# Hybrid layer of windowed attention and gated linear recurrence with layer norms

A Trainium2 kernel in raw Bass for eight cores, and a series of changes to it. Each change is traced through the code, then its result is given.

Each of eight cores handles one batch element in two passes of 1024 tokens, the first of which also takes 16 meta tokens. A pass builds or loads transposed normalized activations in `HT`, then runs rotary windowed attention with meta tokens and sinks, a convolution with a gated recurrence, gated merging into `MX`, and an output projection with residual and layer norm. The kernel is written for explicit engine queues: `P.op` and `P.dma` record which bytes of SBUF and PSUM each instruction reads and writes, and insert semaphore waits for earlier readers and writers, same-engine ones included except on PE. Most weights stream through the four-slot ring `wz` on the pool queue, most other transfers use the sp queue, and eight PSUM banks are handed out by `next_z` and `next_s` or named directly. Many buffers share bytes at different phases, so the order in which the Python code emits instructions decides what each buffer holds.

## The inputs

The reference program's inputs, by name, type and shape, before any split over the cores:

~~~text
x: float32 [8, 2048, 2048]
meta_tokens: float32 [16, 2048]
ln_emb_g: float32 [2048]
ln_emb_b: float32 [2048]
w_in: float32 [1, 2048, 12800]
b_in: float32 [1, 12800]
conv_w: float32 [1, 4, 2048]
conv_b: float32 [1, 2048]
w_ra: float32 [1, 8, 256, 256]
b_ra: float32 [1, 2048]
w_ri: float32 [1, 8, 256, 256]
b_ri: float32 [1, 2048]
lru_lambda: float32 [1, 2048]
sinks: float32 [1, 32]
w_rnn_out: float32 [1, 2048, 2048]
w_attn_out: float32 [1, 2048, 2048]
w_o: float32 [1, 2048, 2048]
b_o: float32 [1, 2048]
ln_g: float32 [1, 2048]
ln_b: float32 [1, 2048]
~~~

## The kernel

This version passes the check below.

~~~python
import contextlib
import numpy as np
import ml_dtypes
import concourse.bass as bass
import concourse.mybir as mybir
from concourse.bass_utils import run_bass_kernel_spmd
F32 = mybir.dt.float32
BF16 = mybir.dt.bfloat16
AF = mybir.ActivationFunctionType
ALU = mybir.AluOpType
D = 2048
SEQ = 2048
NMETA = 16
NT = 1024
OFF_GR, OFF_Q, OFF_K, OFF_V, OFF_GA, OFF_G = 2048, 4096, 6144, 6400, 6656, 8704
D_IN = 12800
LN_EPS = 1e-5
ALPHA = 2.0 ** 0.25
ENGS = ("pe", "act", "dve", "pool", "sp")
SBUF_BYTES = 229376
RING = 4
class Space:
    def __init__(self, nbytes):
        self.n = nbytes // 4
        self.wsem = np.full((4, self.n), -1, np.int16)
        self.wval = np.zeros((4, self.n), np.int32)
        self.rd = {}
    def reader(self, s):
        if s not in self.rd:
            self.rd[s] = np.zeros((4, self.n), np.int32)
        return self.rd[s]
class Prog:
    def __init__(self, nc):
        self.nc = nc
        self.q = {e: [] for e in ENGS}
        self.cnt = {e: 0 for e in ENGS}
        self.seen = {e: {} for e in ENGS}
        self.ids = {}
        self.names = []
        self.total = {}
        self.space = {"S": Space(SBUF_BYTES), "P": Space(16384)}
        self.base = {}
        self.cache = {}
        self.keyw = {}
        self.keyr = {}
        for e in ENGS:
            self.sem(e)
    def sem(self, name):
        if name not in self.ids:
            self.ids[name] = len(self.names)
            self.names.append(name)
        return self.ids[name]
    def place(self, name, space, off):
        self.base[name] = (space, off)
    def runs(self, ap):
        t = ap.tensor.name
        key = (t, ap.offset, ap.ap, ap.dtype)
        if key in self.cache:
            return self.cache[key]
        space, base = self.base[t]
        esz = 2 if ap.dtype == BF16 else 4
        dims = [tuple(d) for d in ap.ap]
        row = dims[0][0]
        p0, off = ap.offset // row, ap.offset % row
        q0, q1 = p0 // 32, (p0 + dims[0][1] - 1) // 32 + 1
        free = [(s, c) for s, c in dims[1:] if s != 0 and c > 1]
        size = 1
        while free and free[-1][0] == size:
            size *= free.pop()[1]
        starts = [off]
        for s, c in free:
            starts = [x + s * i for x in starts for i in range(c)]
        out = []
        for x in starts:
            out.append(((base + x * esz) // 4, (base + (x + size) * esz + 3) // 4))
        r = (space, slice(q0, q1), out)
        self.cache[key] = r
        return r
    def need(self, eng, s, v, waits):
        if v <= 0 or (s == self.ids["pe"] and eng == "pe"):
            return
        if self.seen[eng].get(s, 0) >= v:
            return
        waits[s] = max(waits.get(s, 0), v)
    def deps(self, eng, reads, writes, keys_r=(), keys_w=()):
        waits = {}
        for ap in list(reads) + list(writes):
            space, qs, rr = self.runs(ap)
            sp = self.space[space]
            for a, b in rr:
                sem = sp.wsem[qs, a:b]
                lo, hi = int(sem.min()), int(sem.max())
                if hi < 0:
                    continue
                val = sp.wval[qs, a:b]
                if lo == hi:
                    self.need(eng, lo, int(val.max()), waits)
                else:
                    for s in np.unique(sem):
                        if s >= 0:
                            self.need(eng, int(s), int(val[sem == s].max()), waits)
        for ap in writes:
            space, qs, rr = self.runs(ap)
            for s, arr in self.space[space].rd.items():
                for a, b in rr:
                    self.need(eng, s, int(arr[qs, a:b].max()), waits)
        for k in keys_r:
            for s, v in self.keyw.get(k, {}).items():
                self.need(eng, s, v, waits)
        for k in keys_w:
            for src in (self.keyw, self.keyr):
                for s, v in src.get(k, {}).items():
                    self.need(eng, s, v, waits)
        for s, v in waits.items():
            self.seen[eng][s] = v
            self.q[eng].append(("wait", s, v))
    def commit(self, s, v, reads, writes, keys_r=(), keys_w=()):
        for ap in reads:
            space, qs, rr = self.runs(ap)
            arr = self.space[space].reader(s)
            for a, b in rr:
                arr[qs, a:b] = v
        for ap in writes:
            space, qs, rr = self.runs(ap)
            sp = self.space[space]
            for a, b in rr:
                sp.wsem[qs, a:b] = s
                sp.wval[qs, a:b] = v
                for arr in sp.rd.values():
                    arr[qs, a:b] = 0
        for k in keys_r:
            self.keyr.setdefault(k, {})[s] = v
        for k in keys_w:
            self.keyw[k] = {s: v}
            self.keyr[k] = {}
    def op(self, eng, fn, reads=(), writes=(), signal=True):
        self.deps(eng, reads, writes)
        s = self.ids[eng]
        self.commit(s, self.cnt[eng] + 1, reads, writes)
        if signal:
            self.cnt[eng] += 1
            self.q[eng].append(("op", fn, s, 1))
        else:
            self.q[eng].append(("op", fn, None, 0))
    def raw(self, eng, fn):
        self.q[eng].append(("op", fn, None, 0))
    def dma(self, queue, sem, parts):
        s = self.sem(sem)
        if self.total.get(s, 0) > 0:
            w = {}
            self.need(queue, s, self.total[s], w)
            for k, v in w.items():
                self.seen[queue][k] = v
                self.q[queue].append(("wait", k, v))
        for fn, r, w, kr, kw in parts:
            self.deps(queue, r, w, kr, kw)
            self.q[queue].append(("op", fn, s, 16))
        self.total[s] = self.total.get(s, 0) + 16 * len(parts)
        for fn, r, w, kr, kw in parts:
            self.commit(s, self.total[s], r, w, kr, kw)
    def finish(self):
        for e in ENGS:
            waits = {}
            for o in ENGS:
                if o != e:
                    self.need(e, self.ids[o], self.cnt[o], waits)
            for s, v in self.total.items():
                self.need(e, s, v, waits)
            for s, v in waits.items():
                self.q[e].append(("wait", s, v))
    def emit(self):
        nc = self.nc
        with contextlib.ExitStack() as st:
            sems = [st.enter_context(nc.semaphore("sem_" + n)) for n in self.names]
            block = st.enter_context(nc.Block())
            def replay(e, name):
                for item in self.q[name]:
                    if item[0] == "wait":
                        e.wait_ge(sems[item[1]], item[2])
                    else:
                        _, fn, s, inc = item
                        ins = fn(e)
                        if s is not None:
                            ins.then_inc(sems[s], inc)
            @block.tensor
            def _(e):
                replay(e, "pe")
            @block.scalar
            def _(e):
                replay(e, "act")
            @block.vector
            def _(e):
                replay(e, "dve")
            @block.gpsimd
            def _(e):
                replay(e, "pool")
            @block.sync
            def _(e):
                replay(e, "sp")
BASE, END = 20608, 229368
def build_program():
    nc = bass.Bass("TRN2", target_bir_lowering=False)
    P = Prog(nc)
    def din(name, shape, dt=F32):
        return nc.dram_tensor(name, list(shape), dt, kind="ExternalInput").ap()
    x_d = din("x", [SEQ, D])
    meta_d = din("meta", [NMETA, D])
    w_in_d = din("w_in", [98, 128, 16, 128])
    w_v_d = din("w_v", [128, 16, 256])
    w_g_d = din("w_g", [8, 128, 2, 2, 256])
    w_rnn_d = din("w_rnn_out", [16, 128, 16, 128])
    w_att_d = din("w_attn_out", [16, 128, 16, 128])
    w_o_d = din("w_o", [4, 128, 16, 512])
    cst_d = din("cst", [128, 516])
    ge_d = din("ge_bc", [128, D])
    be_d = din("be_bc", [128, D])
    bo_d = din("bo_bc", [128, D])
    lg_d = din("lg_bc", [128, D])
    lb_d = din("lb_bc", [128, D])
    cos_d = din("cos_t", [128, NMETA + SEQ])
    sin_d = din("sin_t", [128, NMETA + SEQ])
    sink_d = din("sink_rows", [8, 512])
    cb_d = din("cst_b", [128, 384 + 512], BF16)
    out_d = nc.dram_tensor("out", [SEQ, D], F32, kind="ExternalOutput").ap()
    r_d = nc.dram_tensor("r_s", [SEQ, D], F32, kind="Internal").ap()
    ht_d = nc.dram_tensor("ht_s", [128, 16, NT], BF16, kind="Internal").ap()
    sbuf_t = nc.alloc_sbuf_tensor_at("s_all", [128, (END - BASE) // 4], F32, offset=BASE)
    sbuf = sbuf_t[:]
    P.place(sbuf.tensor.name, "S", BASE)
    def sb(name, shape, dt, off):
        n = int(np.prod(shape)) * (2 if dt == BF16 else 4)
        assert BASE <= off and off + n <= END and off % 32 == 0, (name, off, n, END - off - n)
        w0, cnt = (off - BASE) // 4, int(np.prod(shape))
        v = sbuf[:, w0:w0 + (n + 3) // 4]
        if dt == BF16:
            v = v.bitcast(BF16)
        v = v[:, 0:cnt]
        if len(shape) == 2:
            v = v.rearrange("p (a b) -> p a b", a=shape[0])
        elif len(shape) == 3:
            v = v.rearrange("p (a b c) -> p a b c", a=shape[0], b=shape[1])
        return v
    top = [BASE]
    def bump(name, shape, dt):
        n = int(np.prod(shape)) * (2 if dt == BF16 else 4)
        t = sb(name, shape, dt, top[0])
        top[0] += (n + 31) // 32 * 32
        return t
    cst = bump("cst", [516], F32)
    cstb = bump("cstb", [896], BF16)
    bin_c, convw, convb = cst[:, 0:100], cst[:, 100:164], cst[:, 164:180]
    hbra, hbri, lam, bv_bc = cst[:, 180:196], cst[:, 196:212], cst[:, 212:228], cst[:, 228:484]
    identb, mask_c, mask_p = cstb[:, 0:128], cstb[:, 128:256], cstb[:, 256:384]
    ON = cstb[:, 384:896].rearrange("p (a b) -> p a b", a=8)
    hbin_c = bump("hbin", [100], F32)
    cl, hcl = bump("cl", [16], F32), bump("hcl", [16], F32)
    eps_t, one_t = bump("eps", [1], F32), bump("one", [1], F32)
    ones = bump("ones", [64], BF16)
    halo = bump("halo", [16, 3], F32)
    hlast = bump("hlast", [16], F32)
    mv_all = bump("mv", [17, 2], F32)
    rs_all = bump("rs", [17], F32)
    stats = [bump(f"stats{i}", [4, 6], F32) for i in range(2)]
    sums = [bump(f"sums{i}", [4, 2], F32) for i in range(3)]
    sred = [bump(f"sred{i}", [2, 2], F32) for i in range(2)]
    smean = [bump(f"smean{i}", [4], F32) for i in range(2)]
    KTP = bump("ktp", [4, 128], BF16)
    VtP = bump("vtp", [4, 64], BF16)
    KM = bump("km", [4, 48], BF16)
    VM = bump("vm", [4, 2, 64], BF16)
    PM = [bump(f"pm{i}", [512], BF16) for i in range(2)]
    ring0 = top[0]
    wz = [bump(f"wz{i}", [16, 128], BF16) for i in range(4)]
    wv2 = [sb(f"wv{i}", [16, 256], BF16, ring0 + 8192 * i) for i in range(2)]
    wg = [bump(f"wg{i}", [2, 2, 256], BF16) for i in range(2)]
    stg = sb("stg", [16, 128], BF16, top[0] - 4096)
    HT0 = top[0]
    OG0 = HT0 + 33280
    AT0 = OG0 + 32768
    MX0 = AT0 + 32768
    F0 = MX0 + 32768
    F_BYTES = (END - F0) // 32 * 32
    FE = F0 + F_BYTES
    regs = [HT0, OG0]
    HT = [sb("ht0", [16, NMETA + NT], BF16, HT0), sb("ht1", [16, NT], BF16, OG0)]
    OG = [sb("og0", [16, NT], BF16, OG0), sb("og1", [16, NT], BF16, HT0)]
    AT = sb("at", [16, NT], BF16, AT0)
    MX = sb("mx", [16, NT], BF16, MX0)
    xb = [sb(f"xb{i}", [D], F32, AT0 + 8192 * i) for i in range(4)]
    Gt, Bt = sb("gt", [D], F32, OG0), sb("bt", [D], F32, OG0 + 8192)
    h16 = [sb(f"h16{i}", [D], BF16, OG0 + 16384 + 4096 * i) for i in range(3)]
    Qg = [sb("qg0", [4, NT], BF16, MX0), sb("qg1", [4, NT], BF16, MX0 + 24576)]
    cosT = sb("cos", [NMETA + NT], F32, MX0 + 8192)
    sinT = sb("sin", [NMETA + NT], F32, MX0 + 8192 + 4160)
    ab = [sb(f"ab{i}", [2, 512], BF16, MX0 + 16512 + 2048 * i) for i in range(2)]
    hTm = sb("htm", [16, 48], BF16, MX0 + 16512 + 4096)
    rt = [sb(f"rt{i}", [512], F32, F0 + 2048 * i) for i in range(4)]
    gz = [sb(f"gz{i}", [512], F32, F0 + 8192 + 4096 * i) for i in range(2)]
    gs = [sb(f"gs{i}", [512], F32, F0 + 8192 + 4096 * i + 2048) for i in range(2)]
    wv_f = sb("wvf", [16, 256], BF16, F0 + 8192)
    KT = sb("kt", [4, NT], BF16, F0 + 20800)
    Vt = sb("vt", [8, 4, 64], BF16, F0 + 28992)
    PT = [[sb(f"pt{i}{j}", [2, 512], BF16, F0 + 33088 + 4096 * i + 2048 * j) for j in range(2)] for i in range(2)]
    lt = sb("lt", [512], F32, F0 + 41280)
    ogt = sb("ogt", [512], F32, F0 + 16384)
    WX = NMETA + NT
    xr = sb("xr", [2, 3 + WX], F32, MX0)
    xc = sb("xc", [2, WX], F32, MX0 + 8352)
    xcb = sb("xcb", [2, WX], BF16, MX0 + 16672)
    s1b = [sb(f"s1{i}", [512], F32, MX0 + 20832 + 2048 * i) for i in range(2)]
    tr = [sb("tr0", [WX], F32, MX0 + 24928), sb("tr1", [WX], F32, F0)]
    ti = [sb(f"ti{i}", [WX], F32, F0 + 4160 * (1 + i)) for i in range(2)]
    a2 = sb("a2", [2, WX], F32, F0 + 4160 * 3)
    tA, tB = sb("ta", [NT], F32, FE - 8192), sb("tb", [NT], F32, FE - 4096)
    G2, B2 = sb("g2", [D], F32, F0), sb("b2", [D], F32, F0 + 8192)
    xj = [sb(f"xj{i}", [D], F32, F0 + 16384 + 8192 * i) for i in range(2)]
    hj = sb("hj", [D], BF16, F0 + 32768)
    wo01 = sb("wo01", [2, 16, 512], BF16, F0)
    wo23 = [sb(f"wo23{i}", [2, 16, 512], BF16, regs[i]) for i in range(2)]
    jk = [sb(f"jk{i}", [512], BF16, F0 + 32768 + 1024 * i) for i in range(2)]
    ry = [sb(f"ry{i}", [D], F32, AT0 + 8192 * i) for i in range(3)]
    LG, LB = sb("lg", [D], F32, AT0 + 24576), sb("lb", [D], F32, FE - 8192)
    BK = []
    for i in range(8):
        t = nc.alloc_psum_tensor(f"ps{i}", [128, 512], F32)
        P.place(t[:].tensor.name, "P", 2048 * i)
        BK.append(t[:])
    SETS = {"exp_and_others": (AF.Exp, AF.Tanh), "sqrt_and_others": (AF.Sqrt,), "natural_log_exp_and_others": (AF.Exp, AF.Ln)}
    loaded = [""]
    def table(name):
        if loaded[0] != name:
            loaded[0] = name
            P.raw("act", lambda e: e.preload_act_table_set(name))
    def act(out, in_, func, scale=None, bias=None, accum=None):
        kw = {}
        if func not in (AF.Identity, AF.Square) and func not in SETS.get(loaded[0], ()):
            table([n for n, fs in SETS.items() if func in fs][0])
        rd, wr = [in_], [out]
        if scale is not None:
            kw["scale"] = scale
            if not isinstance(scale, float):
                rd.append(scale)
        if bias is not None:
            kw["bias"] = bias
            rd.append(bias)
        if accum is not None:
            kw["accum_out"] = accum
            wr.append(accum)
        P.op("act", lambda e: e.activation(out=out, in_=in_, func=func, **kw), rd, wr)
    def tt(out, a, b, op):
        P.op("dve", lambda e: e.tensor_tensor(out=out, in0=a, in1=b, op=op), [a, b], [out])
    def ts(out, a, s1, s2, op0, op1=None):
        rd = [a] + [s for s in (s1, s2) if s is not None and not isinstance(s, float)]
        if op1 is None:
            P.op("dve", lambda e: e.tensor_scalar(out=out, in0=a, scalar1=s1, scalar2=None, op0=op0), rd, [out])
        else:
            P.op("dve", lambda e: e.tensor_scalar(out=out, in0=a, scalar1=s1, scalar2=s2, op0=op0, op1=op1), rd, [out])
    def stt(out, a, s, b, op0, op1):
        rd = [a, b] + ([] if isinstance(s, float) else [s])
        P.op("dve", lambda e: e.scalar_tensor_tensor(out=out, in0=a, scalar=s, in1=b, op0=op0, op1=op1), rd, [out])
    def copy(out, a):
        P.op("dve", lambda e: e.tensor_copy(out=out, in_=a), [a], [out])
    def recip(out, a):
        P.op("dve", lambda e: e.reciprocal(out=out, in_=a), [a], [out])
    def memset(out, v):
        P.op("dve", lambda e: e.memset(out, v), [], [out])
    def mm(out, lhsT, rhs, start, stop):
        P.op("pe", lambda e: e.matmul(out, lhsT=lhsT, rhs=rhs, start=start, stop=stop), [lhsT, rhs], [out], signal=stop)
    dctr = [0]
    def rsem():
        dctr[0] += 1
        return f"d{dctr[0] % 12}"
    def load(queue, sem, dst, src, kr=()):
        P.dma(queue, sem, [(lambda e: e.dma_start(out=dst, in_=src), [], [dst], kr, ())])
    def store(queue, sem, dst, src, kw=()):
        P.dma(queue, sem, [(lambda e: e.dma_start(out=dst, in_=src), [src], [], (), kw)])
    zpool = [[0, 1, 2]]
    zctr = [0]
    def next_z():
        zctr[0] += 1
        return BK[zpool[0][zctr[0] % len(zpool[0])]]
    sctr = [0]
    def next_s():
        sctr[0] += 1
        return BK[3 + sctr[0] % 3]
    wctr = [0]
    def wtile(src):
        i = wctr[0] % RING
        wctr[0] += 1
        load("pool", f"w{i}", wz[i][:], src)
        return wz[i]
    def wvtile():
        i = wctr[0] % RING
        assert i % 2 == 0
        wctr[0] += 2
        load("pool", f"w{i}", wv2[i // 2][:], w_v_d)
        return wv2[i // 2]
    TQ, TK, TGA, TGR, TMG = 32, 48, 50, 16, 66
    ONE_T = one_t[:]
    def sums_to_rstd(mean, var, rs):
        act(rs, var, AF.Sqrt, bias=eps_t[0:rs.ap[0][1], :])
        recip(rs, rs)
    def norm_stats(x, n, slot, st):
        for j in range(4):
            P.op("dve", lambda e, j=j: e.bn_stats(out=st[0:n, j, :], in_=x[0:n, j * 512:(j + 1) * 512]), [x[0:n, j * 512:(j + 1) * 512]], [st[0:n, j, :]])
        mvv = mv_all[0:n, slot, :]
        P.op("dve", lambda e: e.bn_aggr(out=mvv, in_=st[0:n].rearrange("p a b -> p (a b)")), [st[0:n]], [mvv])
        sums_to_rstd(mv_all[0:n, slot, 0:1], mv_all[0:n, slot, 1:2], rs_all[0:n, slot:slot + 1])
    def norm_h(x, n, slot, g, b, dst):
        stt(x[0:n, :], x[0:n, :], mv_all[0:n, slot, 0:1], g[0:n, :], ALU.subtract, ALU.mult)
        stt(dst[0:n, :], x[0:n, :], rs_all[0:n, slot:slot + 1], b[0:n, :], ALU.mult, ALU.add)
    def tr_group(bank, h, kc0, nk, n):
        v = bank.bitcast(BF16)
        for j in range(nk):
            o, s = v[:, j * n:(j + 1) * n], h[0:n, (kc0 + j) * 128:(kc0 + j + 1) * 128]
            idn = identb[0:n, 0:n]
            P.op("pe", lambda e, o=o, s=s, idn=idn: e.transpose(out=o, in_=s, identity=idn), [s, idn], [o], signal=(j == nk - 1))
        return v[:, 0:nk * n].rearrange("p (a b) -> p a b", a=nk)
    def do_pass(ps):
        OFF = NMETA if ps == 0 else 0
        hT, og = HT[ps], OG[ps]
        W = OFF + NT
        chunks = [(OFF, 512), (OFF + 512, 512)]
        chunks_m = ([(0, NMETA)] if ps == 0 else []) + chunks
        def z_mm(zb, w, cs, n, src=None):
            s = hT if src is None else src
            for kc in range(16):
                mm(zb[:, 0:n], w[:, kc, :], s[:, kc, cs:cs + n], kc == 0, kc == 15)
        att_q = []
        budget = [0.0]
        rate = [1.0]
        def pump():
            budget[0] += rate[0]
            while budget[0] >= 1.0:
                budget[0] -= 1.0
                if att_q:
                    att_q.pop(0)()
        abctr = [0]
        def rope(zA, zB, bA, bB, cs, n):
            i = abctr[0] % 2
            abctr[0] += 1
            d = ab[i]
            c, s = cosT[:, cs:cs + n], sinT[:, cs:cs + n]
            t1, t2, t3, t4 = [r[:, 0:n] for r in rt]
            stt(t1, zA[:, 0:n], bA, c, ALU.add, ALU.mult)
            stt(t4, zA[:, 0:n], bA, s, ALU.add, ALU.mult)
            stt(t2, zB[:, 0:n], bB, s, ALU.add, ALU.mult)
            stt(t3, zB[:, 0:n], bB, c, ALU.add, ALU.mult)
            tt(d[:, 0, 0:n], t1, t2, ALU.subtract)
            tt(d[:, 1, 0:n], t3, t4, ALU.add)
            return d
        def move(pairs):
            P.dma("sp", rsem(), [(lambda e, o=o, s=s: e.dma_start(out=o, in_=s), [s], [o], (), ()) for o, s in pairs])
        def k_out(d, cs, n):
            prs = []
            for kh in range(4):
                for A in range(2):
                    for half in range(2):
                        r0 = half * 64 + A * 32
                        src = d[kh * 32:kh * 32 + 32, A, 0:n]
                        if n == NMETA:
                            prs.append((KM[r0:r0 + 32, kh, half * 32:half * 32 + NMETA], src))
                        else:
                            prs.append((KT[r0:r0 + 32, kh, cs - OFF:cs - OFF + n], src))
            move(prs)
        def q_out(d, kh, p, cs, n):
            prs = []
            for hh in range(4):
                for A in range(2):
                    r0 = (hh % 2) * 64 + A * 32
                    prs.append((Qg[kh % 2][r0:r0 + 32, 2 * p + hh // 2, cs - OFF:cs - OFF + n], d[hh * 32:hh * 32 + 32, A, 0:n]))
            move(prs)
        def pair_chunk(wA, wB, cs, n, tA_, out):
            zA = next_z()
            z_mm(zA, wA, cs, n)
            pump()
            zB = next_z()
            z_mm(zB, wB, cs, n)
            pump()
            out(rope(zA, zB, bin_c[:, tA_:tA_ + 1], bin_c[:, tA_ + 1:tA_ + 2], cs, n), cs, n)
        def q_pair(kh, p):
            t0 = TQ + 4 * kh + 2 * p
            wA, wB = wtile(w_in_d[t0]), wtile(w_in_d[t0 + 1])
            def chunk(ci):
                cs, n = chunks[ci]
                pair_chunk(wA, wB, cs, n, t0, lambda d, cs, n: q_out(d, kh, p, cs, n))
            return chunk
        def k_tiles():
            wA, wB = wtile(w_in_d[TK]), wtile(w_in_d[TK + 1])
            def chunk(cs, n):
                pair_chunk(wA, wB, cs, n, TK, k_out)
            return chunk
        def v_block(wv, b):
            zb = next_z()
            for kc in range(16):
                mm(zb[:, 0:256], hT[:, kc, OFF + b * 128:OFF + b * 128 + 128], wv[:, kc, :], kc == 0, kc == 15)
            tt(Vt[:, b, :, :], zb[:, 0:256].rearrange("p (a b) -> p a b", a=4), bv_bc.rearrange("p (a b) -> p a b", a=4), ALU.add)
        def v_meta(wv):
            zb = next_z()
            for kc in range(16):
                mm(zb[0:48, 0:256], hTm[:, kc, :], wv[:, kc, :], kc == 0, kc == 15)
            for half in range(2):
                r0 = half * 32
                tt(VM[r0:r0 + 16, :, half, :], zb[r0:r0 + 16, 0:256].rearrange("p (a b) -> p a b", a=4), bv_bc[r0:r0 + 16].rearrange("p (a b) -> p a b", a=4), ALU.add)
        p0 = 0 if ps == 0 else NMETA + NT
        def rope_tables():
            load("sp", "cos", cosT[:, 0:W], cos_d[:, p0:p0 + W])
            load("sp", "sin", sinT[:, 0:W], sin_d[:, p0:p0 + W])
        zpool[0] = [0, 1, 2]
        if ps == 0:
            blocks = [(meta_d, NMETA, 0, 16)] + [(x_d[b * 128:b * 128 + 128, :], 128, NMETA + b * 128, b) for b in range(8)]
            def ld_x(bi):
                src, n, col0, slot = blocks[bi]
                load("sp", f"x{bi % 4}", xb[bi % 4][0:n, :], src)
            ld_x(0)
            load("sp", "cstb", cstb[:], cb_d)
            ld_x(1)
            load("sp", "gt", Gt[:], ge_d)
            load("sp", "bt", Bt[:], be_d)
            ld_x(2)
            ld_x(3)
            load("sp", "cst", cst[:], cst_d)
            memset(eps_t[:], LN_EPS)
            memset(one_t[:], 1.0)
            wv = wv_f
            load("pool", "wvf", wv, w_v_d)
            def stage_a(bi):
                src, n, col0, slot = blocks[bi]
                x = xb[bi % 4]
                norm_stats(x, n, slot, stats[bi % 2])
                norm_h(x, n, slot, Gt, Bt, h16[bi % 3])
                if bi + 4 < 9:
                    ld_x(bi + 4)
            def stage_b(bi):
                src, n, col0, slot = blocks[bi]
                if bi == 0:
                    v = tr_group(BK[3], h16[0], 0, 16, n)
                    act(hT[:, :, 0:n], v, AF.Identity)
                    memset(hTm[:], 0.0)
                    copy(hTm[:, :, 0:16], hT[:, :, 0:16])
                    copy(hTm[:, :, 32:48], hT[:, :, 0:16])
                    return
                for g in range(2):
                    v = tr_group(next_s(), h16[bi % 3], 8 * g, 8, n)
                    act(hT[:, 8 * g:8 * g + 8, col0:col0 + n], v, AF.Identity)
            def setup():
                rope_tables()
                memset(ones[:], 1.0)
                memset(halo[:], 0.0)
                memset(hlast[:], 0.0)
                memset(VM[:], 0.0)
                memset(KM[:], 0.0)
                memset(PM[0][:], 0.0)
                memset(PM[1][:], 0.0)
                ts(hbin_c[:], bin_c, 0.5, None, ALU.mult)
                ts(hbra, hbra, 0.5, None, ALU.mult)
                ts(hbri, hbri, 0.5, None, ALU.mult)
            stage_a(0)
            stage_a(1)
            kt = None
            for bi in range(9):
                if bi + 2 < 9:
                    stage_a(bi + 2)
                stage_b(bi)
                if bi == 1:
                    setup()
                    v_meta(wv)
                if bi >= 2:
                    v_block(wv, bi - 2)
                if bi == 2:
                    kt = k_tiles()
                if bi == 5:
                    kt(0, NMETA)
                    kt(*chunks[0])
                if bi == 6:
                    qc = q_pair(0, 0)
                    qc(0)
            v_block(wv, 7)
            table("natural_log_exp_and_others")
            for i in range(2):
                load("sp", f"sk{i}", lt[64:72, :], sink_d)
                act(PM[i][64:72, :], lt[64:72, :], AF.Exp)
            act(cl[:], lam, AF.Exp, scale=-1.0)
            act(cl[:], cl[:], AF.Ln, bias=ONE_T)
            ts(hcl[:], cl[:], -4.0, None, ALU.mult)
            ts(cl[:], cl[:], -8.0, None, ALU.mult)
            kt(*chunks[1])
            qc(1)
            for kh in range(4):
                copy(KTP[:, kh, :], KT[:, kh, NT - 128:NT])
            copy(VtP[:], Vt[:, 7, :, :])
            qc = q_pair(0, 1)
            qc(0)
            qc(1)
        else:
            rope_tables()
            table("natural_log_exp_and_others")
            kt = k_tiles()
            kt(*chunks[0])
            kt(*chunks[1])
            for p in range(2):
                qc = q_pair(0, p)
                qc(0)
                qc(1)
            wv = wvtile()
            for b in range(8):
                v_block(wv, b)
        def scores(kh, n, which):
            q = Qg[kh % 2]
            q0 = n * 128
            if which == 0:
                ks, msk = KT[:, kh, q0:q0 + 128], mask_c
            else:
                ks, msk = (KT[:, kh, q0 - 128:q0] if n > 0 else KTP[:, kh, :]), mask_p
            pt = PT[n % 2][which]
            bks = []
            for half in range(2):
                r0 = half * 64
                b = next_s()
                bks.append(b)
                mm(b.rearrange("p (a b) -> p a b", a=4), ks[r0:r0 + 64, :], q[r0:r0 + 64, :, q0:q0 + 128], True, True)
            for half in range(2):
                act(pt[:, half, :], bks[half], AF.Exp, scale=0.125)
            v = pt[:].rearrange("p h (a b) -> p (h a) b", a=4)
            m = msk.unsqueeze(1).broadcast_to([128, 8, 128])
            P.op("dve", lambda e: e.tensor_tensor(out=v, in0=v, in1=m, op=ALU.mult), [pt[:], msk], [pt[:]])
        def meta_scores(kh, n):
            b = next_s()
            mm(b[0:48, :].rearrange("p (a b) -> p a b", a=4), KM[:, kh, :], Qg[kh % 2][:, :, n * 128:n * 128 + 128], True, True)
            act(PM[n % 2][0:48, :], b[0:48, :], AF.Exp, scale=0.125)
        def weighted(kh, n):
            ob, db = BK[6], BK[7]
            first = ps == 0 and n == 0
            ptc, ptp = PT[n % 2]
            pm = PM[n % 2]
            vc = Vt[:, n, kh, :]
            vp = Vt[:, n - 1, kh, :] if n > 0 else VtP[:, kh, :]
            for bank, wh in ((db, 1), (ob, 0)):
                seqs = []
                for half in range(2):
                    s = [(ones[:] if wh else vc, ptc[:, half, :])]
                    if not first:
                        s.append((ones[:] if wh else vp, ptp[:, half, :]))
                    s.append((ON[0:72, 2 * kh + half, :] if wh else VM[0:72, kh, half, :], pm[0:72, :]))
                    seqs.append(s)
                ns = len(seqs[0])
                for si in range(ns):
                    for half in range(2):
                        r0 = half * 64
                        mm(bank[r0:r0 + 64, :], seqs[half][si][0], seqs[half][si][1], si == 0, si == ns - 1)
            act(lt[:], db, AF.Ln)
            act(lt[:], lt[:], AF.Exp, scale=-1.0)
            q0 = n * 128
            dst = og[:, 4 * kh:4 * kh + 4, q0:q0 + 128]
            v4 = lambda a: a.rearrange("p (a b) -> p a b", a=4)
            if kh == 0:
                tt(dst, v4(ob), v4(lt[:]), ALU.mult)
            else:
                tt(ogt[:], ob, lt[:], ALU.mult)
                tt(dst, v4(ogt[:]), dst, ALU.mult)
        def att_items(kh):
            def ev(n):
                scores(kh, n, 0)
                meta_scores(kh, n)
            def od(n):
                if n < 8 and not (ps == 0 and n == 0):
                    scores(kh, n, 1)
                if n > 0:
                    weighted(kh, n - 1)
            items = []
            for n in range(9):
                if n < 8:
                    items.append(lambda n=n: ev(n))
                items.append(lambda n=n: od(n))
            return items
        gctr = [0]
        def ga_tile(j, late):
            w = wtile(w_in_d[TGA + j])
            for cs, n in chunks:
                zb = next_z()
                z_mm(zb, w, cs, n)
                pump()
                i = gctr[0] % 2
                gctr[0] += 1
                z, s = gz[i][:], gs[i][:]
                ts(z, zb, bin_c[:, TGA + j:TGA + j + 1], -80.0, ALU.add, ALU.max)
                act(s, z, AF.Exp, scale=-1.0)
                act(s, s, AF.Ln, bias=ONE_T)
                act(s, s, AF.Exp, scale=-1.0)
                dst = og[:, j, cs - OFF:cs - OFF + n]
                if late:
                    tt(s, z, s, ALU.mult)
                    tt(dst, s, dst, ALU.mult)
                else:
                    tt(dst, z, s, ALU.mult)
        rate[0] = 17.0 / 16.0
        for kh in range(3):
            att_q.extend(att_items(kh))
            budget[0] = 0.0
            qk = q_pair(kh + 1, 0)
            qk(0)
            qk(1)
            ga_tile(4 * kh + 4, False)
            ga_tile(4 * kh + 5, False)
            qk = q_pair(kh + 1, 1)
            qk(0)
            qk(1)
            ga_tile(4 * kh + 6, False)
            ga_tile(4 * kh + 7, False)
            while att_q:
                att_q.pop(0)()
        att_q.extend(att_items(3))
        rate[0] = 17.0 / 11.0
        for j in range(4):
            ga_tile(j, True)
        def xr_tile(ft):
            f2 = ft % 2
            copy(xr[:, f2, 0:3], halo[:, ft, :])
            w = wtile(w_in_d[ft])
            for cs, n in chunks_m:
                zb = next_z()
                z_mm(zb, w, cs, n)
                pump()
                act(xr[:, f2, 3 + cs:3 + cs + n], zb[:, 0:n], AF.Identity, bias=bin_c[:, ft:ft + 1])
        def conv(ft):
            f2 = ft % 2
            o = xc[:, f2, 0:W]
            ts(o, xr[:, f2, 3:3 + W], convw[:, 4 * ft:4 * ft + 1], convb[:, ft:ft + 1], ALU.mult, ALU.add)
            for k in range(1, 4):
                stt(o, xr[:, f2, 3 - k:3 - k + W], convw[:, 4 * ft + k:4 * ft + k + 1], o, ALU.mult, ALU.add)
            copy(halo[:, ft, :], xr[:, f2, W:W + 3])
            copy(xcb[:, f2, 0:W], o)
        def gates(nb):
            g = wg[nb % 2]
            for f2 in range(2):
                ft = 2 * nb + f2
                for gi, (dst, hb) in enumerate(((tr[f2], hbra), (ti[f2], hbri))):
                    for cs, n in chunks_m:
                        b = next_s()
                        for kc in range(2):
                            mm(b[:, 0:n], g[:, gi, kc, f2 * 128:f2 * 128 + 128], xcb[:, kc, cs:cs + n], kc == 0, kc == 1)
                        act(dst[:, cs:cs + n], b[:, 0:n], AF.Tanh, scale=0.5, bias=hb[:, ft:ft + 1])
        def decay(nb):
            for f2 in range(2):
                ft = 2 * nb + f2
                u = ti[f2][:, 0:W]
                stt(u, u, 1.0, xc[:, f2, 0:W], ALU.add, ALU.mult)
                t = tr[f2][:, 0:W]
                act(a2[:, f2, 0:W], t, AF.Exp, scale=cl[:, ft:ft + 1], bias=cl[:, ft:ft + 1])
                act(t, t, AF.Exp, scale=hcl[:, ft:ft + 1], bias=hcl[:, ft:ft + 1])
        def roots():
            act(a2[:, :, 0:W], a2[:, :, 0:W], AF.Sqrt, scale=-1.0, bias=ONE_T)
            if ps == 0:
                memset(a2[:, :, 0:1], 1.0)
        def scan(ft):
            f2 = ft % 2
            u, a, x = ti[f2][:, 0:W], tr[f2][:, 0:W], a2[:, f2, 0:W]
            stt(u, u, 0.25, x, ALU.mult, ALU.mult)
            h0 = hlast[:, ft:ft + 1]
            P.op("dve", lambda e: e.tensor_tensor_scan(out=u, data0=a, data1=u, initial=h0, op0=ALU.mult, op1=ALU.add), [u, a, h0], [u])
            copy(h0, u[:, W - 1:W])
        s1ctr = [0]
        def gr_tile(ft):
            f2 = ft % 2
            w = wtile(w_in_d[TGR + ft])
            for cs, n in chunks:
                zb = next_z()
                z_mm(zb, w, cs, n)
                s = s1b[s1ctr[0] % 2][:]
                s1ctr[0] += 1
                act(s, zb, AF.Tanh, scale=0.5, bias=hbin_c[:, TGR + ft:TGR + ft + 1])
                stt(s, s, 1.0, ti[f2][:, cs:cs + n], ALU.add, ALU.mult)
                stt(AT[:, ft, cs - OFF:cs - OFF + n], zb, bin_c[:, TGR + ft:TGR + ft + 1], s, ALU.add, ALU.mult)
        def load_wg(nb):
            load("pool", f"wg{nb % 2}", wg[nb % 2][:], w_g_d[nb])
        load_wg(0)
        xr_tile(0)
        xr_tile(1)
        while att_q:
            att_q.pop(0)()
        conv(0)
        conv(1)
        zpool[0] = [0, 1, 2, 6, 7]
        gates(0)
        for nb in range(1, 8):
            decay(nb - 1)
            xr_tile(2 * nb)
            roots()
            conv(2 * nb)
            scan(2 * nb - 2)
            scan(2 * nb - 1)
            xr_tile(2 * nb + 1)
            conv(2 * nb + 1)
            load_wg(nb)
            gr_tile(2 * nb - 2)
            gr_tile(2 * nb - 1)
            gates(nb)
        decay(7)
        TB_ = [6, 7]
        zpool[0] = [0, 1, 2, 6, 7]
        def mg_tile(c, dst, t):
            w = wtile(w_in_d[t])
            for cs, n in chunks:
                zb = next_z()
                z_mm(zb, w, cs, n)
                act(dst[:, cs - OFF:cs - OFF + n], zb, AF.Tanh, scale=0.5, bias=hbin_c[:, t:t + 1])
        def y_tile(c, w_d, src, dst, last):
            w = wtile(w_d[c])
            for t0 in (0, 512):
                zb = next_z()
                z_mm(zb, w, t0, 512, src)
                d = dst[:, t0:t0 + 512]
                stt(d, d, 1.0, zb, ALU.add, ALU.mult)
                if last:
                    tt(MX[:, c, t0:t0 + 512], tA[:, t0:t0 + 512], tB[:, t0:t0 + 512], ALU.add)
        jobs = []
        jctr = [0]
        def gb_res():
            load("sp", "gt", G2[:], ge_d)
            load("sp", "bt", B2[:], be_d)
            load("sp", "xj0", xj[0][:], bo_d)
            ts(G2[:], G2[:], ALPHA, None, ALU.mult)
            stt(B2[:], B2[:], ALPHA, xj[0][:], ALU.mult, ALU.add)
        def gb_emb():
            load("sp", "gt", G2[:], ge_d)
            load("sp", "bt", B2[:], be_d)
        def res_job(k, b):
            def pre():
                load("sp", f"xj{k % 2}", xj[k % 2][:], x_d[b * 128:b * 128 + 128, :])
            def run():
                x = xj[k % 2]
                stt(x[:], x[:], mv_all[:, b, 0:1], G2[:], ALU.subtract, ALU.mult)
                stt(x[:], x[:], rs_all[:, b:b + 1], B2[:], ALU.mult, ALU.add)
                store("sp", f"xs{k % 2}", r_d[b * 128:b * 128 + 128, :], x[:], kw=[f"r{b}"])
            return pre, run, None
        def emb_job(k, b):
            def pre():
                load("sp", f"xj{k % 2}", xj[k % 2][:], x_d[b * 128:b * 128 + 128, :])
            def run():
                x = xj[k % 2]
                norm_stats(x, 128, b, stats[k % 2])
                norm_h(x, 128, b, G2, B2, hj)
            def post():
                for g in range(2):
                    v = tr_group(BK[6 + g], hj, 8 * g, 8, 128)
                    act(stg[:, 8 * g:8 * g + 8, :], v, AF.Identity)
                store("sp", "hts", ht_d[:, :, (b - 8) * 128:(b - 7) * 128], stg[:], kw=[f"ht{b - 8}"])
            return pre, run, post
        res = [res_job(k, 8 * ps + k) for k in range(8)]
        emb = [emb_job(k, 8 + k) for k in range(8)] if ps == 0 else []
        def side(step):
            s = step - 2
            if s == 0:
                gb_res()
                res[0][0]()
                res[1][0]()
            if 1 <= s <= 8:
                res[s - 1][1]()
                if s + 1 < 8:
                    res[s + 1][0]()
            if ps == 0:
                if s == 8:
                    gb_emb()
                    emb[0][0]()
                    emb[1][0]()
                if 11 <= s <= 18:
                    emb[s - 11][2]()
                if 10 <= s <= 17:
                    emb[s - 10][1]()
                    if s - 8 < 8:
                        emb[s - 8][0]()
            w0 = 20 if ps == 0 else 12
            if w0 <= s < w0 + 8:
                i = s - w0
                cg, q = i // 4, i % 4
                load("pool", f"wo{i % 4}", wo01[:, cg, 4 * q:4 * q + 4, :], w_o_d[cg, :, 4 * q:4 * q + 4, :])
        def merge_c(c):
            if c > 0:
                mg_tile(c, tA, TMG + c)
                mg_tile(c, tB, TMG + 16 + c)
            side(2 * c)
            y_tile(c, w_att_d, og, tB, False)
            side(2 * c + 1)
            y_tile(c, w_rnn_d, AT, tA, True)
        mg_tile(0, tA, TMG)
        roots()
        scan(14)
        scan(15)
        mg_tile(0, tB, TMG + 16)
        gr_tile(14)
        gr_tile(15)
        zpool[0] = [0, 1, 2, 3, 4, 5]
        for c in range(16):
            merge_c(c)
        zpool[0] = [0, 1, 2, 3, 4, 5, 6, 7]
        wb = wo23[ps]
        for i in range(8):
            cg, q = i // 4, i % 4
            load("pool", f"wp{i % 4}", wb[:, cg, 4 * q:4 * q + 4, :], w_o_d[2 + cg, :, 4 * q:4 * q + 4, :])
        def ld_r(tb):
            b = 8 * ps + tb
            load("sp", f"ry{tb % 3}", ry[tb % 3][:], r_d[b * 128:b * 128 + 128, :], kr=[f"r{b}"])
        def out_mm(tb, cg):
            zb = next_z()
            w = wo01[:, cg] if cg < 2 else wb[:, cg - 2]
            for kc in range(16):
                mm(zb, MX[:, kc, tb * 128:tb * 128 + 128], w[:, kc, :], kc == 0, kc == 15)
            y = ry[tb % 3][:, cg * 512:cg * 512 + 512]
            stt(y, zb, 0.5, y, ALU.mult, ALU.add)
            s = sums[tb % 3]
            act(jk[0], y, AF.Identity, accum=s[:, cg, 0:1])
            act(jk[1], y, AF.Square, accum=s[:, cg, 1:2])
        def finalize(tb):
            s, r, m = sums[tb % 3], sred[tb % 2], smean[tb % 2]
            y = ry[tb % 3]
            tt(r[:], s[:, 0:2, :], s[:, 2:4, :], ALU.add)
            tt(m[:, 0:2], r[:, 0, :], r[:, 1, :], ALU.add)
            ts(m[:, 0:2], m[:, 0:2], 1.0 / D, None, ALU.mult)
            tt(m[:, 2:3], m[:, 0:1], m[:, 0:1], ALU.mult)
            tt(m[:, 1:2], m[:, 1:2], m[:, 2:3], ALU.subtract)
            sums_to_rstd(None, m[:, 1:2], m[:, 3:4])
            stt(y[:], y[:], m[:, 0:1], LG[:], ALU.subtract, ALU.mult)
            stt(y[:], y[:], m[:, 3:4], LB[:], ALU.mult, ALU.add)
            b = 8 * ps + tb
            store("sp", f"out{tb % 3}", out_d[b * 128:b * 128 + 128, :], y[:])
            if tb + 3 < 8:
                ld_r(tb + 3)
        for tb in range(3):
            ld_r(tb)
        load("sp", "gt", LG[:], lg_d)
        load("sp", "bt", LB[:], lb_d)
        for tb in range(3):
            out_mm(tb, 0)
            out_mm(tb, 1)
        for tb in range(3):
            out_mm(tb, 2)
            out_mm(tb, 3)
            finalize(tb)
            if ps == 0 and tb == 0:
                for q in range(4):
                    load("sp", f"hq{q}", HT[1][:, 4 * q:4 * q + 4, :], ht_d[:, 4 * q:4 * q + 4, :], kr=[f"ht{b}" for b in range(8)])
        for tb in range(3, 8):
            for cg in range(4):
                out_mm(tb, cg)
            finalize(tb)
    do_pass(0)
    do_pass(1)
    P.finish()
    P.emit()
    return nc
def _host_layout(inp):
    f = np.float32
    x = np.ascontiguousarray(inp["x"], dtype=f)
    cols = lambda v: np.asarray(v, f).reshape(-1, 128).T
    bc = lambda v: np.ascontiguousarray(np.broadcast_to(np.asarray(v, f).reshape(1, -1), (128, np.asarray(v).size)))
    b_in = np.asarray(inp["b_in"], f)[0]
    w_in = np.asarray(inp["w_in"], f)[0]
    order = list(range(0, OFF_Q))
    for kh in range(4):
        for p in range(2):
            for A in range(2):
                for hh in range(4):
                    c0 = OFF_Q + (8 * kh + 4 * p + hh) * 64 + 32 * A
                    order += list(range(c0, c0 + 32))
    for A in range(2):
        for kh in range(4):
            c0 = OFF_K + kh * 64 + 32 * A
            order += list(range(c0, c0 + 32))
    order += list(range(OFF_GA, D_IN))
    order = np.array(order)
    tiles = lambda w: np.ascontiguousarray(w.reshape(16, 128, -1, 128).transpose(2, 1, 0, 3))
    bins = np.zeros((128, 100), f)
    bins[:, 0:98] = cols(b_in[order])
    conv_w = np.asarray(inp["conv_w"], f)[0]
    convw = conv_w.reshape(4, 16, 128).transpose(2, 1, 0).reshape(128, 64)
    sinks = np.asarray(inp["sinks"], f)[0]
    sink_rows = np.zeros((8, 512), f)
    for kh in range(4):
        for half in range(2):
            for i in range(4):
                sink_rows[kh * 2 + half, i * 128:(i + 1) * 128] = sinks[8 * kh + 2 * i + half]
    s = np.arange(128)[:, None]
    q = np.arange(128)[None, :]
    on = np.zeros((128, 8, 64), f)
    for v in range(8):
        r0 = (v % 2) * 32
        on[r0:r0 + 16, v, :] = 1.0
        on[64 + v, v, :] = 1.0
    cst_b = np.concatenate([np.eye(128, dtype=f), (s <= q).astype(f), (s > q).astype(f), on.reshape(128, 512)], axis=1)
    half = 32
    inv = (10000.0 ** (-np.arange(half, dtype=f) / half)).astype(f)
    pos = np.arange(NMETA + SEQ, dtype=f)
    ang = (pos[None, :] * inv[:, None]).astype(f)
    cst = np.zeros((128, 516), f)
    cst[:, 0:100] = bins
    cst[:, 100:164] = convw
    cst[:, 164:180] = cols(inp["conv_b"][0])
    cst[:, 180:196] = cols(inp["b_ra"][0])
    cst[:, 196:212] = cols(inp["b_ri"][0])
    cst[:, 212:228] = cols(inp["lru_lambda"][0])
    cst[:, 228:484] = b_in[OFF_V:OFF_V + 256][None, :]
    wr = np.asarray(inp["w_ra"], f)[0].reshape(8, 2, 128, 256).transpose(0, 2, 1, 3)
    wi = np.asarray(inp["w_ri"], f)[0].reshape(8, 2, 128, 256).transpose(0, 2, 1, 3)
    common = {
        "meta": np.ascontiguousarray(inp["meta_tokens"], dtype=f),
        "w_in": tiles(w_in[:, order]),
        "w_v": np.ascontiguousarray(w_in[:, OFF_V:OFF_V + 256].reshape(16, 128, 256).transpose(1, 0, 2)),
        "w_g": np.ascontiguousarray(np.stack([wr, wi], axis=2)),
        "w_rnn_out": tiles(np.asarray(inp["w_rnn_out"], f)[0]),
        "w_attn_out": tiles(np.asarray(inp["w_attn_out"], f)[0]),
        "w_o": np.ascontiguousarray(np.asarray(inp["w_o"], f)[0].reshape(16, 128, 4, 512).transpose(2, 1, 0, 3)),
        "cst": cst,
        "ge_bc": bc(inp["ln_emb_g"]),
        "be_bc": bc(inp["ln_emb_b"]),
        "bo_bc": bc(inp["b_o"][0]),
        "lg_bc": bc(inp["ln_g"][0]),
        "lb_bc": bc(inp["ln_b"][0]),
        "cos_t": np.ascontiguousarray(np.tile(np.cos(ang).astype(f), (4, 1))),
        "sin_t": np.ascontiguousarray(np.tile(np.sin(ang).astype(f), (4, 1))),
        "sink_rows": sink_rows,
        "cst_b": np.ascontiguousarray(cst_b.astype(ml_dtypes.bfloat16)),
    }
    maps = []
    for b in range(8):
        m = dict(common)
        m["x"] = np.ascontiguousarray(x[b])
        maps.append(m)
    return maps
def kernel(**inputs):
    nc = build_program()
    maps = _host_layout(inputs)
    res = run_bass_kernel_spmd(nc, maps, core_ids=list(range(8)))
    out = np.stack([np.asarray(r["out"], dtype=np.float32) for r in res.results], axis=0)
    return out
~~~

## The check

Each version is built for the chip and then run in the instruction-level simulator with its race detector on. The run must end, and the outputs must be finite and agree with the reference within bounds. A version can fail by a data race (a PSUM bank conflict among them), a semaphore race, a deadlock, NaN or inf, wrong values, a read of memory that it has not written, or a refusal by the build. The simulator fills memory that was never written with NaN and refuses most reads of bytes that still belong to an earlier tile.

## Change 1, to the kernel above

~~~diff
--- before.py
+++ after.py
@@ -743,8 +743,6 @@
         def decay(nb):
             for f2 in range(2):
                 ft = 2 * nb + f2
-                u = ti[f2][:, 0:W]
-                stt(u, u, 1.0, xc[:, f2, 0:W], ALU.add, ALU.mult)
                 t = tr[f2][:, 0:W]
                 act(a2[:, f2, 0:W], t, AF.Exp, scale=cl[:, ft:ft + 1], bias=cl[:, ft:ft + 1])
                 act(t, t, AF.Exp, scale=hcl[:, ft:ft + 1], bias=hcl[:, ft:ft + 1])
@@ -755,6 +753,7 @@
         def scan(ft):
             f2 = ft % 2
             u, a, x = ti[f2][:, 0:W], tr[f2][:, 0:W], a2[:, f2, 0:W]
+            stt(u, u, 1.0, xc[:, f2, 0:W], ALU.add, ALU.mult)
             stt(u, u, 0.25, x, ALU.mult, ALU.mult)
             h0 = hlast[:, ft:ft + 1]
             P.op("dve", lambda e: e.tensor_tensor_scan(out=u, data0=a, data1=u, initial=h0, op0=ALU.mult, op1=ALU.add), [u, a, h0], [u])
~~~

The change moves the step that forms `(ti + 1) * xc` from `decay` to the start of `scan`. Two things are to be checked: whether `xc[:, f2, 0:W]` at each `scan(ft)` still holds the `conv` output of that same `ft`, and whether `ti[f2]` keeps the `gates` output of that block, unmodified, until `scan` reads it.

`xc` has two slots, chosen by `f2 = ft % 2`, and `conv(ft)` overwrites slot `ft % 2`. In the loop over `nb` the order is `decay(nb - 1)`, `xr_tile(2 * nb)`, `roots()`, `conv(2 * nb)`, `scan(2 * nb - 2)`, `scan(2 * nb - 1)`. For `nb` = 1, `conv(2)` fills slot 0, and then `scan(0)` reads slot 0 in its new first line. It multiplies the gate of tile 0 by the convolution of tile 2.

The odd tile is spared, because `conv(2 * nb + 1)` comes after both scans. Tiles 14 and 15 are scanned after the loop with no later `conv`. So the even tiles 0 to 12, seven of sixteen in each pass, get the wrong input. `deps` orders the read after the write of `conv`, so there is no race, only the wrong tile.

`ti[f2]` is written by `gates(nb - 1)`. `decay` no longer touches it, and `gates(nb)` comes after the scans and `gr_tile`, so this place holds. The recurrence still carries the wrong products into `AT` and the output.

Verdict: it gives wrong values.

Result: the version gave wrong values.

~~~text
output 0 (8, 2048, 2048): relative error 5.063e-02 (under 2e-2 is asked for); farthest at (4, 1549, 1608): -0.6921082735061646 for -1.0328764915466309
~~~

## Change 2, to the kernel above

~~~diff
--- before.py
+++ after.py
@@ -224,22 +224,12 @@
     out_d = nc.dram_tensor("out", [SEQ, D], F32, kind="ExternalOutput").ap()
     r_d = nc.dram_tensor("r_s", [SEQ, D], F32, kind="Internal").ap()
     ht_d = nc.dram_tensor("ht_s", [128, 16, NT], BF16, kind="Internal").ap()
-    sbuf_t = nc.alloc_sbuf_tensor_at("s_all", [128, (END - BASE) // 4], F32, offset=BASE)
-    sbuf = sbuf_t[:]
-    P.place(sbuf.tensor.name, "S", BASE)
     def sb(name, shape, dt, off):
         n = int(np.prod(shape)) * (2 if dt == BF16 else 4)
         assert BASE <= off and off + n <= END and off % 32 == 0, (name, off, n, END - off - n)
-        w0, cnt = (off - BASE) // 4, int(np.prod(shape))
-        v = sbuf[:, w0:w0 + (n + 3) // 4]
-        if dt == BF16:
-            v = v.bitcast(BF16)
-        v = v[:, 0:cnt]
-        if len(shape) == 2:
-            v = v.rearrange("p (a b) -> p a b", a=shape[0])
-        elif len(shape) == 3:
-            v = v.rearrange("p (a b c) -> p a b c", a=shape[0], b=shape[1])
-        return v
+        t = nc.alloc_sbuf_tensor_at("s_" + name, [128] + list(shape), dt, offset=off)
+        P.place(t[:].tensor.name, "S", off)
+        return t
     top = [BASE]
     def bump(name, shape, dt):
         n = int(np.prod(shape)) * (2 if dt == BF16 else 4)
@@ -261,7 +251,7 @@
     mv_all = bump("mv", [17, 2], F32)
     rs_all = bump("rs", [17], F32)
     stats = [bump(f"stats{i}", [4, 6], F32) for i in range(2)]
-    sums = [bump(f"sums{i}", [4, 2], F32) for i in range(3)]
+    sums = [bump(f"sums{i}", [4, 2], F32) for i in range(2)]
     sred = [bump(f"sred{i}", [2, 2], F32) for i in range(2)]
     smean = [bump(f"smean{i}", [4], F32) for i in range(2)]
     KTP = bump("ktp", [4, 128], BF16)
@@ -297,7 +287,6 @@
     rt = [sb(f"rt{i}", [512], F32, F0 + 2048 * i) for i in range(4)]
     gz = [sb(f"gz{i}", [512], F32, F0 + 8192 + 4096 * i) for i in range(2)]
     gs = [sb(f"gs{i}", [512], F32, F0 + 8192 + 4096 * i + 2048) for i in range(2)]
-    wv_f = sb("wvf", [16, 256], BF16, F0 + 8192)
     KT = sb("kt", [4, NT], BF16, F0 + 20800)
     Vt = sb("vt", [8, 4, 64], BF16, F0 + 28992)
     PT = [[sb(f"pt{i}{j}", [2, 512], BF16, F0 + 33088 + 4096 * i + 2048 * j) for j in range(2)] for i in range(2)]
@@ -317,7 +306,6 @@
     hj = sb("hj", [D], BF16, F0 + 32768)
     wo01 = sb("wo01", [2, 16, 512], BF16, F0)
     wo23 = [sb(f"wo23{i}", [2, 16, 512], BF16, regs[i]) for i in range(2)]
-    jk = [sb(f"jk{i}", [512], BF16, F0 + 32768 + 1024 * i) for i in range(2)]
     ry = [sb(f"ry{i}", [D], F32, AT0 + 8192 * i) for i in range(3)]
     LG, LB = sb("lg", [D], F32, AT0 + 24576), sb("lb", [D], F32, FE - 8192)
     BK = []
@@ -325,16 +313,8 @@
         t = nc.alloc_psum_tensor(f"ps{i}", [128, 512], F32)
         P.place(t[:].tensor.name, "P", 2048 * i)
         BK.append(t[:])
-    SETS = {"exp_and_others": (AF.Exp, AF.Tanh), "sqrt_and_others": (AF.Sqrt,), "natural_log_exp_and_others": (AF.Exp, AF.Ln)}
-    loaded = [""]
-    def table(name):
-        if loaded[0] != name:
-            loaded[0] = name
-            P.raw("act", lambda e: e.preload_act_table_set(name))
     def act(out, in_, func, scale=None, bias=None, accum=None):
         kw = {}
-        if func not in (AF.Identity, AF.Square) and func not in SETS.get(loaded[0], ()):
-            table([n for n, fs in SETS.items() if func in fs][0])
         rd, wr = [in_], [out]
         if scale is not None:
             kw["scale"] = scale
@@ -374,6 +354,8 @@
         P.dma(queue, sem, [(lambda e: e.dma_start(out=dst, in_=src), [], [dst], kr, ())])
     def store(queue, sem, dst, src, kw=()):
         P.dma(queue, sem, [(lambda e: e.dma_start(out=dst, in_=src), [src], [], (), kw)])
+    def table(name):
+        P.raw("act", lambda e: e.preload_act_table_set(name))
     zpool = [[0, 1, 2]]
     zctr = [0]
     def next_z():
@@ -522,8 +504,7 @@
             load("sp", "cst", cst[:], cst_d)
             memset(eps_t[:], LN_EPS)
             memset(one_t[:], 1.0)
-            wv = wv_f
-            load("pool", "wvf", wv, w_v_d)
+            wv = wvtile()
             def stage_a(bi):
                 src, n, col0, slot = blocks[bi]
                 x = xb[bi % 4]
@@ -743,8 +724,6 @@
         def decay(nb):
             for f2 in range(2):
                 ft = 2 * nb + f2
-                u = ti[f2][:, 0:W]
-                stt(u, u, 1.0, xc[:, f2, 0:W], ALU.add, ALU.mult)
                 t = tr[f2][:, 0:W]
                 act(a2[:, f2, 0:W], t, AF.Exp, scale=cl[:, ft:ft + 1], bias=cl[:, ft:ft + 1])
                 act(t, t, AF.Exp, scale=hcl[:, ft:ft + 1], bias=hcl[:, ft:ft + 1])
@@ -755,6 +734,7 @@
         def scan(ft):
             f2 = ft % 2
             u, a, x = ti[f2][:, 0:W], tr[f2][:, 0:W], a2[:, f2, 0:W]
+            stt(u, u, 1.0, xc[:, f2, 0:W], ALU.add, ALU.mult)
             stt(u, u, 0.25, x, ALU.mult, ALU.mult)
             h0 = hlast[:, ft:ft + 1]
             P.op("dve", lambda e: e.tensor_tensor_scan(out=u, data0=a, data1=u, initial=h0, op0=ALU.mult, op1=ALU.add), [u, a, h0], [u])
@@ -863,12 +843,12 @@
                     gb_emb()
                     emb[0][0]()
                     emb[1][0]()
-                if 11 <= s <= 18:
-                    emb[s - 11][2]()
                 if 10 <= s <= 17:
                     emb[s - 10][1]()
                     if s - 8 < 8:
                         emb[s - 8][0]()
+                if 11 <= s <= 18:
+                    emb[s - 11][2]()
             w0 = 20 if ps == 0 else 12
             if w0 <= s < w0 + 8:
                 i = s - w0
@@ -907,11 +887,11 @@
                 mm(zb, MX[:, kc, tb * 128:tb * 128 + 128], w[:, kc, :], kc == 0, kc == 15)
             y = ry[tb % 3][:, cg * 512:cg * 512 + 512]
             stt(y, zb, 0.5, y, ALU.mult, ALU.add)
-            s = sums[tb % 3]
-            act(jk[0], y, AF.Identity, accum=s[:, cg, 0:1])
-            act(jk[1], y, AF.Square, accum=s[:, cg, 1:2])
+            s = sums[tb % 2]
+            act(zb, y, AF.Identity, accum=s[:, cg, 0:1])
+            act(zb, y, AF.Square, accum=s[:, cg, 1:2])
         def finalize(tb):
-            s, r, m = sums[tb % 3], sred[tb % 2], smean[tb % 2]
+            s, r, m = sums[tb % 2], sred[tb % 2], smean[tb % 2]
             y = ry[tb % 3]
             tt(r[:], s[:, 0:2, :], s[:, 2:4, :], ALU.add)
             tt(m[:, 0:2], r[:, 0, :], r[:, 1, :], ALU.add)
~~~

The change gives each buffer its own tensor, loads the first pass's V weights through the ring, drops `jk` and the table tracking, keeps two `sums`, and reorders work in `scan` and `side`. Two things are to be checked: whether `wv2[0]` holds the V weights until `v_block(wv, 7)` has read them, and whether `sums[tb % 2]` holds only block `tb`'s sums when `finalize(tb)` reads it.

`wvtile()` takes ring index 0 and advances `wctr` to 2. Its tile `wv2[0]` is 8192 bytes at `ring0`, exactly the bytes of `wz[0]` and `wz[1]`. At `bi` = 2 `k_tiles()` takes indices 2 and 3. At `bi` = 6, after `v_block(wv, 4)`, `q_pair(0, 0)` calls `wtile` with `wctr` 4 and 5, which are indices 0 and 1 again.

Those loads write Q weights over the V weights. At `bi` = 7 `v_block(wv, 5)` reads `wv[:, kc, :]`, whose first bytes now belong to `wz[0]`, a separate tensor since `sb` allocates one per name. The simulator refuses such a read. The harm is real on a chip too: blocks 5 to 7 would multiply by Q weights.

`sums[tb % 2]` also fails: `out_mm(2, 0)` and `out_mm(2, 1)` overwrite block 0's partial sums before `finalize(0)`. So do `scan`, which reads `xc` after the next even `conv`, `side`, which overwrites `hj` before `post`, and `gates`, whose `AF.Tanh` follows a preload of `natural_log_exp_and_others`. All of these stand later in program order than `v_block(wv, 5)`.

Verdict: it reads memory that it has not written, or goes out of bounds.

Result: the version read memory that it had not written, or went out of bounds.

~~~text
RuntimeError: Attempt to read data for sbuf tensor s_wv0_73 (id: 36) accessed memory that's potentially conflicting with
  - s_wz0_69 (line 230, 
~~~

## Change 3, to the kernel above

~~~diff
--- before.py
+++ after.py
@@ -317,7 +317,6 @@
     hj = sb("hj", [D], BF16, F0 + 32768)
     wo01 = sb("wo01", [2, 16, 512], BF16, F0)
     wo23 = [sb(f"wo23{i}", [2, 16, 512], BF16, regs[i]) for i in range(2)]
-    jk = [sb(f"jk{i}", [512], BF16, F0 + 32768 + 1024 * i) for i in range(2)]
     ry = [sb(f"ry{i}", [D], F32, AT0 + 8192 * i) for i in range(3)]
     LG, LB = sb("lg", [D], F32, AT0 + 24576), sb("lb", [D], F32, FE - 8192)
     BK = []
@@ -908,8 +907,8 @@
             y = ry[tb % 3][:, cg * 512:cg * 512 + 512]
             stt(y, zb, 0.5, y, ALU.mult, ALU.add)
             s = sums[tb % 3]
-            act(jk[0], y, AF.Identity, accum=s[:, cg, 0:1])
-            act(jk[1], y, AF.Square, accum=s[:, cg, 1:2])
+            act(zb, y, AF.Identity, accum=s[:, cg, 0:1])
+            act(zb, y, AF.Square, accum=s[:, cg, 1:2])
         def finalize(tb):
             s, r, m = sums[tb % 3], sred[tb % 2], smean[tb % 2]
             y = ry[tb % 3]
~~~

The change removes the `jk` scratch buffers and sends the unused main output of the two accumulating activations in `out_mm` to the PSUM bank `zb`. Two things are to be checked: whether the next matmul group given the same bank waits for both activation writes to `zb`, and whether `stt` has finished reading the matmul result from `zb` before the first activation overwrites it.

Each `out_mm` call issues two activations that write all 512 fp32 columns of `zb`, so the byte range that `runs` records is the whole bank in four quadrants. `need` exempts only PE from waiting on its own semaphore, so the Square activation waits for the Identity one, and `wsem` and `wval` then hold the Square's ACT count. Any later `mm` into that bank finds this writer in `deps` and waits for that count, which covers both writes. This does not depend on which pool `next_z` is cycling through.

`stt` reads `zb` and writes `y` on DVE under one count. The Identity activation reads `y` and writes `zb`, so `deps` makes ACT wait for that count through both buffers, and the increment is attached to `stt` itself. The matmul result has been consumed before it is overwritten.

The scratch values are never read. The Trainium skill ("PSUM — Partial Sum Buffer") allows 4-byte ScalarE writes and says that they leave the accumulation bits alone. Every `mm` group passes `start` on its first matmul, which overwrites them. No use of `jk` is left.

Verdict: it passes the check.

Result: the version passed the check.

## Change 4, on top of change 3

~~~diff
--- before.py
+++ after.py
@@ -317,6 +317,7 @@
     hj = sb("hj", [D], BF16, F0 + 32768)
     wo01 = sb("wo01", [2, 16, 512], BF16, F0)
     wo23 = [sb(f"wo23{i}", [2, 16, 512], BF16, regs[i]) for i in range(2)]
+    jk = [sb(f"jk{i}", [512], BF16, F0 + 32768 + 1024 * i) for i in range(2)]
     ry = [sb(f"ry{i}", [D], F32, AT0 + 8192 * i) for i in range(3)]
     LG, LB = sb("lg", [D], F32, AT0 + 24576), sb("lb", [D], F32, FE - 8192)
     BK = []
@@ -862,12 +863,12 @@
                     gb_emb()
                     emb[0][0]()
                     emb[1][0]()
-                if 11 <= s <= 18:
-                    emb[s - 11][2]()
                 if 10 <= s <= 17:
                     emb[s - 10][1]()
                     if s - 8 < 8:
                         emb[s - 8][0]()
+                if 11 <= s <= 18:
+                    emb[s - 11][2]()
             w0 = 20 if ps == 0 else 12
             if w0 <= s < w0 + 8:
                 i = s - w0
@@ -906,11 +907,11 @@
                 mm(zb, MX[:, kc, tb * 128:tb * 128 + 128], w[:, kc, :], kc == 0, kc == 15)
             y = ry[tb % 3][:, cg * 512:cg * 512 + 512]
             stt(y, zb, 0.5, y, ALU.mult, ALU.add)
-            s = sums[tb % 3]
+            s = sums[tb % 2]
             act(zb, y, AF.Identity, accum=s[:, cg, 0:1])
             act(zb, y, AF.Square, accum=s[:, cg, 1:2])
         def finalize(tb):
-            s, r, m = sums[tb % 3], sred[tb % 2], smean[tb % 2]
+            s, r, m = sums[tb % 2], sred[tb % 2], smean[tb % 2]
             y = ry[tb % 3]
             tt(r[:], s[:, 0:2, :], s[:, 2:4, :], ALU.add)
             tt(m[:, 0:2], r[:, 0, :], r[:, 1, :], ALU.add)
~~~

The change declares `jk` again without using it, issues each embedding job's `run` ahead of the preceding job's `post` in `side`, and indexes `sums` by `tb % 2`. Two things are to be checked: whether `hj` still holds the block of embedding job `s - 11` when that job's `post` transposes it, and whether `sums[tb % 2]` holds only block `tb`'s partial sums when `finalize(tb)` reads it.

`hj` is one buffer: every `run` of `emb_job` writes it through `norm_h(x, 128, b, G2, B2, hj)`, and every `post` transposes it. At `s` = 11 `side` now calls `emb[1][1]()` first, which fills `hj` with block 9, and then `emb[0][2]()`, which transposes `hj` and stores it in the columns of block 8.

The same happens for `s` = 12 to 17. At `s` = 18 no `run` is due, so only the last slot is right. `ht_d` therefore holds blocks 9 to 15 in slots 0 to 6 and block 15 again in slot 7. `deps` follows emission order, so this is no race. Pass 1 loads `HT[1]` from `ht_d` and computes on activations shifted by 128 rows.

`sums` is indexed by `tb % 2`, and the first loop of `out_mm` fills columns 0 and 1 for `tb` = 0, 1, 2. Block 2 overwrites block 0's entries in `sums[0]`, so `finalize(0)` combines two halves from different blocks: a second fault, in the first 128 rows of each pass. The shifted input comes first in emission order and reaches the whole second pass. The unused `jk` writes nothing.

Verdict: it gives wrong values.

Result: the version gave wrong values.

~~~text
output 0 (8, 2048, 2048): relative error 5.489e-02 (under 2e-2 is asked for); farthest at (7, 1566, 1755): 0.16896313428878784 for -0.2876286208629608
~~~

## Change 5, to the kernel above

~~~diff
--- before.py
+++ after.py
@@ -325,16 +325,8 @@
         t = nc.alloc_psum_tensor(f"ps{i}", [128, 512], F32)
         P.place(t[:].tensor.name, "P", 2048 * i)
         BK.append(t[:])
-    SETS = {"exp_and_others": (AF.Exp, AF.Tanh), "sqrt_and_others": (AF.Sqrt,), "natural_log_exp_and_others": (AF.Exp, AF.Ln)}
-    loaded = [""]
-    def table(name):
-        if loaded[0] != name:
-            loaded[0] = name
-            P.raw("act", lambda e: e.preload_act_table_set(name))
     def act(out, in_, func, scale=None, bias=None, accum=None):
         kw = {}
-        if func not in (AF.Identity, AF.Square) and func not in SETS.get(loaded[0], ()):
-            table([n for n, fs in SETS.items() if func in fs][0])
         rd, wr = [in_], [out]
         if scale is not None:
             kw["scale"] = scale
@@ -374,6 +366,8 @@
         P.dma(queue, sem, [(lambda e: e.dma_start(out=dst, in_=src), [], [dst], kr, ())])
     def store(queue, sem, dst, src, kw=()):
         P.dma(queue, sem, [(lambda e: e.dma_start(out=dst, in_=src), [src], [], (), kw)])
+    def table(name):
+        P.raw("act", lambda e: e.preload_act_table_set(name))
     zpool = [[0, 1, 2]]
     zctr = [0]
     def next_z():
~~~

The change removes `SETS`, `loaded` and the table selection inside `act`, leaving a `table` helper that issues a preload at each explicit call. Two things are to be checked: whether the set holding `AF.Sqrt`, `AF.Tanh`, `AF.Exp` or `AF.Ln` is active at every activation that needs it, and whether `table`, defined after `act`, is bound for every remaining caller with no leftover use of the removed names.

After the change the preload requests left in the code are the two explicit calls `table("natural_log_exp_and_others")`, one in each branch of `do_pass`; `act` requests none. The removed `SETS` listed `AF.Exp` and `AF.Ln` for that set, `AF.Tanh` for `exp_and_others` and `AF.Sqrt` for `sqrt_and_others`.

In pass 0 the call stands after `v_block(wv, 7)`, behind the nine `AF.Sqrt` activations of `stage_a`, which no explicit preload precedes. The sink rows, `cl`, the attention and `ga_tile` then use Exp and Ln, which fit. Next comes `gates(0)`, which issues `AF.Tanh` twelve times (two `f2`, two `gi`, three chunks) with no preload since. `roots()` later issues `AF.Sqrt` under the same set, a second mismatch behind the first. The Trainium skill ("ScalarE: Activation LUTs") says that a function missing from the active set yields a wrong result and that a load must stand ahead of it.

`table` is defined in `build_program` before `do_pass` is called, and no line still names `SETS` or `loaded`, so the second place holds. The mismatch at `gates(0)` is fixed in the emitted ACT instruction stream, before anything runs.

Verdict: the build refuses it.

Result: the version was refused by the build.

~~~text
table: an activation's function isn't in the table set loaded last, on which a chip hangs: load the set that holds the function before using it: ['I-13830 Tanh under set 6', 'I-13833 Tanh under set 6', 'I-13836 Tanh under set 6', 'I-13838 Tanh under set 6', 'I-13840 Tanh under set 6', 'I-13842 Tanh under set 6', 'I-13844 Tanh under set 6', 'I-
~~~
